# A change to a kernel

A Trainium2 kernel in raw Bass. Each change is traced through the code before it is run; then its result is given, and at the end why.

## The inputs

From the reference program:

~~~python
D_MODEL = 1024
BATCH = 1
SEQ = 256
DEPTH = 2
N_MIXERS = 4
D_FF = 2816
MEM_LEN = 256
X_HEADS = 4
X_HEAD_DIM = 128
X_WIDTH = X_HEADS * X_HEAD_DIM
POOL_WINDOWS = (2, 4, 8, 16)
POOL_GROUPS = len(POOL_WINDOWS)
POOL_GROUP_DIM = D_MODEL // POOL_GROUPS
DIFF_HEAD_DIM = 64
DIFF_HEADS = D_MODEL // (2 * DIFF_HEAD_DIM)
DIFF_QK = DIFF_HEADS * 2 * DIFF_HEAD_DIM
DIFF_V = DIFF_HEADS * 2 * DIFF_HEAD_DIM
Q_BLOCK = 128
MLSTM_HEADS = 4
MLSTM_HEAD_DIM = D_MODEL // MLSTM_HEADS
MLSTM_CONV = 4
MLSTM_CHUNK = 64
GLA_HEADS = 4
GLA_KEY_DIM = D_MODEL // 2 // GLA_HEADS
GLA_VALUE_DIM = D_MODEL // GLA_HEADS
GLA_GATE_RANK = 16
GLA_TAU = 16.0
GLA_CHUNK = 64
NORM_EPS = 1e-6
SUBLN_EPS = 1e-5
POOL_IN = D_MODEL + X_WIDTH
DIFF_IN = 2 * DIFF_QK + DIFF_V + X_WIDTH
MLSTM_IN = 4 * D_MODEL + 2 * MLSTM_HEADS + X_WIDTH
GLA_IN = 2 * GLA_HEADS * GLA_KEY_DIM + 2 * D_MODEL + GLA_GATE_RANK + X_WIDTH
MIX_OUT = D_MODEL + X_WIDTH
DEPTH_2 = 1
N_MEM = 256
NEG_INF = -1e30
def setup_inputs(seed=0):
    out = dict(first_inputs(seed))
    for name, value in second_inputs(seed + 1).items():
        if name != "x":
            out[name + "_2"] = value
    return out
def setup_inputs(seed=0):
    import zlib
    import numpy as np
    out = dict(_drawn_inputs(seed))
    spreads = {}
    factors = {'mem_norm_g': 5.274, 'diff_norm_g': 3.784}
    for name, (base, spread) in spreads.items():
        noise = np.random.default_rng([zlib.crc32(name.encode()), seed]).standard_normal(out[name].shape)
        drawn = base * np.exp(spread * noise) if base else spread * noise
        out[name] = __import__('jax').numpy.asarray(drawn.astype(out[name].dtype))
    for name, factor in factors.items():
        out[name] = (out[name] * factor).astype(out[name].dtype)
    return out
~~~

## The kernel

This version passes the check below. Parts that the changes do not touch are left out, as marked.

~~~python
import math
from contextlib import ExitStack
import numpy as np
import concourse.bass as bass
from concourse import mybir
F32 = mybir.dt.float32
F32R = mybir.dt.float32r
ALU = mybir.AluOpType
ACT = mybir.ActivationFunctionType
AX = mybir.AxisListType
P = 128
D = 1024
S = 256
KT = D // P
D_FF = 2816
MID_TILES = D_FF // P
CHUNK = 2048
POOL_WINDOWS = (2, 4, 8, 16)
RAW = 3
RING = 3
COLS = CHUNK // KT
PAIRS = MID_TILES // 2
MEM_TILE = 0
# ... lines 24 to 46 left out
        at, width = TABLES[name]
# ... lines 48 to 59 left out
        half = rot // 2
        perm = np.zeros((P, P))
        cos, sin = np.ones((P, S)), np.zeros((P, S))
        for base in (0, 64):
# ... lines 64 to 87 left out
class Plan:
# ... lines 89 to 91 left out
        self.bank_reader = []
        self.values = 0
        self.c = self.e = self.read = self.m = self.y = self.j = self.u = self.aux = 0
        self.acts = 0
# ... lines 96 to 110 left out
        self.mem = 0
# ... lines 112 to 118 left out
    def chunk(self, kind, source, amid=None, **k):
        self.chunks.append(source)
        item = dict(k, kind=kind, c=self.c, opened=amid is not None)
        if amid:
            self.add("open", chunk=item)
            amid()
        self.items.append(item)
        self.c += 1
        return item
# ... lines 128 to 149 left out
        for half in range(2):
# ... lines 151 to 162 left out
        it = self.add("prep", gain=gain, resid=resid, first=self.acts, acts_free=self.acts_users,
                      x_new=self.x_new, y=self.y, y_chunk=self.y_chunk, x_turned=self.x_turned, n=self.stat,
                      double=double, wait=wait)
# ... lines 166 to 187 left out
    def down(self, source_name, idx, pairs, mid=None):
# ... lines 189 to 201 left out
    def up(self, source, p):
        for k_half in range(2):
            self.chunk("up", (*source, "gate_up", (p, k_half)), k_half=k_half, e=self.e, m=self.m + p, of="x",
                       acts=self.acts, free=self.bank_free(2), early_half=self.early_half)
# ... lines 206 to 214 left out
        self.early_half = False
        self.used("x")
        for t in range(2):
            self.bank_reader.append(("mid_done", 2 * (self.m + p) + t + 1))
# ... lines 219 to 229 stand in the diff
                          last=(p == PAIRS - 1), mid=m, j=self.acc_j, acc_taken=self.acc_taken, turn=None,
                          moved=m + 1 if p == PAIRS - 2 else None)
        return item
    def ffn(self, up, down, idx, between=()):
# ... lines 234 to 239 left out
                between.pop(0)()
        for p in range(PAIRS - 2, PAIRS):
            self.last_down = self.ffn_down((down, idx), p)
        self.m += PAIRS
# ... lines 244 to 253 stand in the diff
                       of=of, acts=self.acts if of == "x" else self.mem, free=self.bank_free(2))
            self.used(of)
            if between and k_half == 0:
                between()
        if dest == "rg":
            for t in range(2):
                self.bank_reader.append(("gated", t + 1))
            self.e += 2
        else:
            for _ in range(2):
                self.values += 1
                self.bank_reader.append(("values_read", self.values))
            self.e += 2
    def ticks(self, groups):
# ... lines 268 to 271 left out
        while todo or weighed or to_turn or to_show or put_out:
# ... lines 273 to 280 left out
            to_weigh, turned = [], None
# ... lines 282 to 371 left out
        self.base = pl.hn
# ... lines 373 to 416 left out
    def downs(slot, name, idx, pairs, between=None):
        for n, _ in enumerate(pl.down(name, idx, pairs, slot)):
# ... lines 419 to 439 left out
    slot = slots(ticks)
# ... lines 441 to 470 left out
    for _ in down:
# ... lines 472 to 484 left out
    slot = slots(ticks, norms)
    def query(pair, mid=slot):
        pl.project(w, pair * COLS, "q", 2 * pair, mid=mid,
                   factors=[2.0 ** (h + 1) * 64 ** -0.5 for h in (2 * pair, 2 * pair + 1)])
    def key(pair, mid=slot):
# ... lines 490 to 537 left out
    slot = slots(ticks, norms)
    def roped_slot(dest, at, which, read, units=()):
# ... lines 540 to 589 left out
    slot = slots(ticks)
# ... lines 591 to 613 left out
def lay_out_chunk(inputs, source, out):
    name, idx, how, at = source
# ... lines 616 to 620 left out
    elif how == "half":
        k_half, col = at
        v = w.reshape(2, 4, P, -1)[k_half][:, :, col:col + 512]
        out.reshape(P, 4, 512)[...] = v.transpose(1, 0, 2)
    elif how == "cols":
        v = w.reshape(KT, P, -1)[:, :, at:at + COLS].transpose(1, 0, 2)
        out.reshape(P, KT, COLS)[...] = v
# ... lines 628 to 632 left out
        out.reshape(P, 2, D)[...] = v
    else:
        out.reshape(P, 8, COLS)[...] = w.reshape(8, P, COLS).transpose(1, 0, 2)
def build(nc, A, plan):
    items = plan.items
    N = plan.c
    assert len(plan.chunks) == N
    with ExitStack() as ctx:
        def sb(name, shape, dt=F32):
            return ctx.enter_context(nc.sbuf_tensor(name, shape, dt))
        def sem(name):
            return ctx.enter_context(nc.semaphore(name))
        raw = sb("raw", [P, RAW, CHUNK])
# ... lines 646 to 655 stand in the diff
        obuf = sb("obuf", [P, KT, S])
        sq = sb("sq", [P, KT, S])
        four = sb("four", [P, 4, 512])
        masked = sb("masked", [P, 2, 384])
        grow = sb("grow", [P, D])
        rb = sb("rb", [P, 2, S])
        stats = sb("stats", [P, 22])
        head_stats = sb("head_stats", [P, 4, 10])
        small = sb("small", [P, 3, 8])
        lam = sb("lam", [P, 12])
        vecs = sb("vecs", [P, N_VECS])
        both_g = sb("both_g", [P, KT])
# ... lines 668 to 675 left out
        PAD = 16
        padded = work[:, 0:KT * (S + PAD)].rearrange("p (k t) -> p k t", t=S + PAD)
        shifted = [work[:, 2176 + 544 * n:2176 + 544 * (n + 1)].rearrange("p (k t) -> p k t", t=S + PAD)
                   for n in range(2)]
        dests = {"q": q_t, "k": k_t, "xq": obuf[:, 4:8], "mem_k": mem_k[:]}
# ... lines 681 to 683 left out
        mem_base = {"mem": MEM_TILE, "mem2": 4}
# ... lines 685 to 700 left out
        rb_of = {"x": rb[:, 0], "mem": rb[:, 1]}
# ... lines 702 to 714 left out
        prod_bank = [ctx.enter_context(nc.psum_tensor(f"prod{b}", [P, 512], F32)) for b in range(2)]
        aux = ctx.enter_context(nc.psum_tensor("aux", [P, 512], F32))
        o_bank = ctx.enter_context(nc.psum_tensor("o_bank", [P, 2, S], F32))
        acc = [b[:] for b in acc_bank]
        prod_flat = [b[:] for b in prod_bank]
        prod = [b[:].rearrange("p (a b) -> p a b", a=2) for b in prod_bank]
        score = acc[0:2]
        def turned_tokens(t, kt):
            bank = (acc[t], acc[t + 2], aux[:], o_bank[:].rearrange("p a b -> p (a b)"))[kt // 2]
# ... lines 724 to 735 left out
        mem_loaded = sem("mem_loaded")
        mem_tok_loaded = sem("mem_tok_loaded")
        gain_row_loaded = sem("gain_row_loaded")
        hi_done = sem("hi_done")
# ... lines 740 to 745 stand in the diff
        silu_done = sem("silu_done")
        mid_done = sem("mid_done")
        blocks_turned = sem("blocks_turned")
        early_blocks_moved = sem("early_blocks_moved")
# ... lines 750 to 758 left out
        acts_lo = sem("acts_lo")
        mem_hi = sem("mem_hi")
        mem_lo = sem("mem_lo")
# ... lines 762 to 767 left out
        rb_done = sem("rb_done")
# ... lines 769 to 774 left out
        turned = sem("turned")
        turned_read = sem("turned_read")
        o_done = sem("o_done")
# ... lines 778 to 786 left out
        lam_part = sem("lam_part")
        dve_step = sem("dve_step")
        stored = sem("stored")
# ... lines 790 to 796 stand in the diff
            return score[j % 2]
        def turned_at(unit):
            return aux[:] if unit["late"] else acc[2]
        def output_at(unit):
            if unit["out_tiles"] == 2 or unit["half"] == 0:
                return o_bank[:].rearrange("p a b -> p (a b)")
# ... lines 803 to 808 stand in the diff
        def up_bank(it, t):
            return acc[2 + t] if it["c"] in (2, 3) else prod_flat[(it["e"] + t) % 2]
        moved = mid_moved_to.rearrange("p (a t n j) -> p n t a j", a=4, t=2, n=2)
        def mid_parts(m):
            tile = mid_tile(m)
            return [mix[:, tile:tile + 2] for mix in (mix_h, mix_l)]
# ... lines 815 to 828 left out
        def bcast(ap, n):
            return ap.unsqueeze(1).broadcast_to([P, n, S])
        @block.sync
        def _(sp):
# ... lines 833 to 844 left out
            for c in range(RAW, N + RAW):
                if c < N:
                    sp.wait_ge(lo_done, c - RAW + 1)
# ... lines 848 to 854 left out
            for n, b in enumerate(BY_TOKENS):
                t, cols = piece(b)
# ... lines 857 to 860 left out
        def _(pool):
# ... lines 862 to 887 left out
            for it in items:
# ... lines 889 to 907 left out
                elif kind == "load_mem2":
                    pool.wait_ge(chunk_used, it["c"])
                    pool.dma_start(mem_tok, A["mem2"]).then_inc(mem_tok_loaded, 16)
# ... lines 911 to 927 left out
        def _(pe):
            seen = {"x": 0, "mem": 0, "mem2": 0}
            pending, late_half = [], []
            def piece_ready(c, k):
                if k < 3:
                    pe.wait_ge(piece_lo, 3 * c + k + 1)
                else:
                    pe.wait_ge(lo_done, c + 1)
            def column_passes(out, slot, a, moving_hi, moving_lo, first, last):
                wh, wl = w_hi[:, slot, a:a + P], w_lo[:, slot, a:a + P]
                pe.matmul(out, wh, moving_hi, start=first, stop=False, skip_group_check=True)
                pe.matmul(out, wh, moving_lo, start=False, stop=False, skip_group_check=True)
                return pe.matmul(out, wl, moving_hi, start=False, stop=last, skip_group_check=True)
            def token_passes(out, slot, a, still_hi, still_lo, first, last, early=None):
                wh, wl = w_hi[:, slot, a:a + 512], w_lo[:, slot, a:a + 512]
                pe.matmul(out, still_hi, wh, start=first, stop=False, skip_group_check=True)
                pe.matmul(out, still_hi, wl, start=False, stop=False, skip_group_check=True)
                if early:
                    pe.wait_ge(early_lo, early)
# ... lines 947 to 954 stand in the diff
                    bank = acc[2 * h + j]
                    for i in range(2):
                        kt = 4 * h + 2 * j + i
                        for t in range(2):
                            mm = pe.transpose(bank[:, i * S + t * P:i * S + (t + 1) * P],
                                              x[:, t, kt * P:(kt + 1) * P], ident)
                    mm.then_inc(x_turned, 1)
            def turn_tokens(it, t):
                pe.wait_ge(x_new, it["x_new"] + 2 * t + 2)
                reader(pe, it["aux_reader"])
                reader(pe, it["o_free"])
                for n in range(4):
                    for i in range(2):
                        kt = 2 * n + i
                        mm = pe.transpose(turned_tokens(t, kt), x[:, t, kt * P:(kt + 1) * P], ident)
                    mm.then_inc(x_turned, 1)
            def turn_pending():
                while pending:
                    it, half = pending.pop(0)
                    if it["kind"] == "prep_halves":
                        turn_tokens(it, half)
                    else:
                        turn_half(it, half)
            def turn_mid(it):
                pe.wait_ge(mid_done, 2 * it["m"] + 2)
                reader(pe, it["aux_reader"])
                for n in range(2):
                    for t in range(2):
                        mm = pe.transpose(aux[:, n * S + t * P:n * S + (t + 1) * P],
# ... lines 984 to 1007 stand in the diff
                        reader(pe, it["free"][t])
                    for k in range(4):
                        kt = 4 * k_half + k
# ... lines 1011 to 1014 left out
                        elif seen[of] < it["acts"] and (t == 0 or it.get("early_half")):
                            pe.wait_ge(lo_done_of, it["acts"] - KT + kt + 1)
                        if it["c"] in (1, 2) and t == 0:
                            piece_ready(it["c"], k)
                        mm = token_passes(up_bank(it, t), slot, k * 512, hi[:, base + kt, tokens(t)],
# ... lines 1020 to 1022 left out
                    if t == 0:
                        if k_half:
                            mm.then_inc(half_done, 1)
                        if not it.get("early_half"):
                            turn_pending()
                if 1 in parts:
                    if k_half:
                        seen[of] = it["acts"]
                    mm.then_inc(chunk_used, 1)
# ... lines 1032 to 1036 left out
            def down_chunk(it, parts):
                slot = it["c"] % RING
                order = BY_TOKENS if it.get("by_tokens") else range(4)
                for n, b in [(n, order[n]) for part in parts for n in (2 * part, 2 * part + 1)]:
# ... lines 1041 to 1043 left out
                    if b == 2 and it["c"] == 6:
                        pe.wait_ge(mid_done, 4)
                    for i, (high, low) in enumerate(down_tiles(it)):
                        mm = token_passes(acc[b], slot, i * D + 512 * (b // 2), high[:, tokens(t)], low[:, tokens(t)],
                                          it["first"] and i == 0, it["last"] and i == 1)
                    if it["last"] and n < 3:
                        mm.then_inc(acc_done, 1)
                    if n == 3:
                        mm.then_inc(chunk_used, 1)
# ... lines 1053 to 1062 left out
            def group_chunk(it):
                pe.wait_ge(acts_lo, it["acts"])
                for g in range(4):
                    if g < 2:
                        reader(pe, it["free"][g])
                    elif g == 2:
                        reader(pe, it["aux_reader"])
                    for half in range(2):
                        for n in range(2):
                            mm = column_passes(group_bank(it, g)[:, half], it["c"] % RING,
                                               (2 * g + n) * COLS + half * P, acts_h[:, 2 * g + n],
                                               acts_l[:, 2 * g + n], n == 0, n == 1)
                    mm.then_inc(group_done if g < 3 else chunk_used, 1)
                seen["x"] = it["acts"]
# ... lines 1077 to 1083 stand in the diff
                        if "mid" in it:
                            pe.wait_ge(mid_lo, it["mid"] + 1)
                        else:
                            pe.wait_ge(mixed, it["mixed"])
                        if it["first"]:
                            free_accumulators(it)
                if it["kind"] == "cols":
                    columns_chunk(it, parts)
                elif it["kind"] == "group":
                    group_chunk(it)
                elif it["kind"] == "down":
                    down_chunk(it, parts)
                else:
                    tokens_chunk(it, parts)
            def scores(it):
                for unit, comp, j in it["S"]:
                    pe.wait_ge(prod_read, unit["need"])
# ... lines 1101 to 1109 left out
                for t in range(2):
                    for unit, comp, j in it["S"]:
# ... lines 1112 to 1114 left out
                        bank = score_at(j)
                        if unit["table"] == "decay":
                            at, width = ((0, 256), (256, 128))[t]
                            mm = pe.matmul(bank[:, at:at + width], dests[k][r0:r1, kt, t * P:(t + 1) * P],
                                           dests[q][r0:r1, qt, S - width:S], start=True, stop=True)
                        else:
                            at, width = unit["shape"][t]
                            for n in range(unit["tiles"]):
                                mm = pe.matmul(bank[:, at:at + width], dests[q][r0:r1, qt + n, t * P:(t + 1) * P],
# ... lines 1124 to 1127 left out
            def turn_weights(it):
                unit, j = it["T"]
                pe.wait_ge(weights_done, unit["t"])
                bank = turned_at(unit)
# ... lines 1132 to 1138 left out
                for m in range(2):
                    for t, (at, width) in enumerate(unit["shape"]):
                        if m * P < width:
                            mm = pe.transpose(bank[:, out:out + P], p_slots[j % 3][:, at + m * P:at + (m + 1) * P],
# ... lines 1143 to 1201 left out
            for it in items:
# ... lines 1203 to 1230 left out
                elif kind == "spread":
                    pe.wait_ge(rstd_done, it["stat"])
                    reader(pe, it["aux_reader"])
                    for t in range(2):
                        mm = pe.matmul(aux[:, t * P:(t + 1) * P], rstd[it["slot"]][:, t:t + 1].broadcast_to([P, P]),
                                       ident, start=True, stop=True)
                    mm.then_inc(aux_done, 1)
                elif kind == "tick":
                    tick(it)
                elif kind == "rope" and it["which"] == "ret":
                    pe.wait_ge(prod_read, it["read"])
# ... lines 1242 to 1245 left out
                elif kind == "head_turn":
                    pe.wait_ge(hn_scaled, it["scaled"])
                    reader(pe, it["aux_reader"])
                    for h in range(2):
                        for t in range(2):
                            mm = pe.transpose(aux[:, h * S + t * P:h * S + (t + 1) * P], hn_on[:, h, t], ident)
                    mm.then_inc(aux_done, 1)
        @block.scalar
        def _(act):
            state = {"split": 0, "target": RING}
            def split(c):
                act.wait_ge(raw_loaded[c % RAW], 16 * (c // RAW))
                if c >= RING:
                    act.wait_ge(chunk_used, c - RING + 1)
                act.copy(w_hi[:, c % RING], raw[:, c % RAW]).then_inc(hi_done, 1)
# ... lines 1261 to 1265 left out
            def square(source, b, n, fresh=None):
                fresh = b == 0 if fresh is None else fresh
                t, cols = piece(b)
                if fresh and n >= 2:
# ... lines 1270 to 1275 stand in the diff
                for n in range(2):
                    ins = act.copy(in_blocks(mid_parts(m)[0][:, n]), moved[:, n])
                ins.then_inc(mid_hi, 1)
            def acts_pair(it, bank):
                act.wait_ge(x_turned, it["x_turned"] + bank + 1)
                for i in range(2):
                    kt = 2 * bank + i
                    act.activation(acts_h[:, kt], acc[bank][:, i * S:(i + 1) * S], ACT.Copy,
                                   scale=gain_col(it["gain"], kt)).then_inc(acts_hi, 1)
            def split_piece(c, k):
                act.wait_ge(piece_loaded[c][k], 16)
                act.copy(w_hi[:, c, quarter(k)], raw[:, c, quarter(k)]).then_inc(hi_done if k == 3 else piece_hi, 1)
            act.wait_ge(ready, 1)
            act.activation(mem_v[:, 1, 0:1], mem_v[:, 0, 0:1], ACT.Silu)
            act.wait_ge(vecs_loaded, 16)
            for it in items:
# ... lines 1292 to 1297 stand in the diff
                    if kind == "down" and it.get("moved") is not None:
                        act.wait_ge(chunk_used, it["c"])
                        moved_high(it["moved"])
                    if kind == "rows_half" and it["k_half"] and it["dest"] == "rg":
                        act.wait_ge(rstd_done, it["stat"])
                        for t in range(2):
                            if t:
                                act.wait_ge(chunk_used, it["c"] + 1)
                            else:
                                act.wait_ge(half_done, it["half"])
                            act.activation(rg[:, t], prod_flat[(it["e"] + t) % 2], ACT.Silu,
                                           scale=rstd["x"][:, t:t + 1]).then_inc(gated, 1)
                    elif kind == "rows_half" and it["k_half"]:
                        act.wait_ge(rstd_done, it["stat"])
                        r = rstd["x" if it["of"] == "x" else "mem"]
                        for t in range(2):
                            if t:
                                act.wait_ge(chunk_used, it["c"] + 1)
                            else:
                                act.wait_ge(half_done, it["half"])
                            act.activation(tok_dests[it["dest"]][:, t, it["at"]:it["at"] + 512],
                                           prod_flat[(it["e"] + t) % 2], ACT.Copy,
                                           scale=r[:, t:t + 1]).then_inc(values_read, 1)
                    elif kind == "up" and it["k_half"]:
# ... lines 1322 to 1324 left out
                        for t in range(2):
                            if t:
                                act.wait_ge(chunk_used, it["c"] + 1)
                            else:
                                act.wait_ge(half_done, it["half"])
                            m = it["m"]
                            if m:
                                act.wait_ge(mid_done, 2 * m + t - 1)
                            act.activation(gate_s[:, t], up_bank(it, t)[:, 0:S], ACT.Silu,
# ... lines 1334 to 1339 stand in the diff
                                act.wait_ge(group_done, g + 1)
                            else:
                                act.wait_ge(chunk_used, it["c"] + 1)
                            for half in range(2):
                                act.activation(mix_h[:, 2 * g + half], group_bank(it, g)[:, half], ACT.Copy,
                                               scale=gain_col("pool_scale", 2 * g + half)).then_inc(mix_hi, 1)
                    state["target"] = it["c"] + 1 + RING
                elif kind == "turn_mid":
                    act.wait_ge(aux_done, it["aux"] + 1)
                    act.copy(mid_parts(it["m"])[0].rearrange("p a b -> p (a b)"), aux[:]).then_inc(mid_hi, 1)
                elif kind == "first_prep":
                    for kt in range(KT):
# ... lines 1352 to 1359 left out
                    for b in range(4):
                        t, cols = piece(b)
                        ins = square(x[:, t, cols], b, 0)
                    ins.then_inc(squared, 1)
                elif kind == "prep":
                    flush(state["target"] - 1)
                    act.wait_ge(chunk_used, it["acts_free"])
                    act.wait_ge(acts_lo, it["first"])
                    for b in (0, 1):
                        act.wait_ge(x_new, it["x_new"] + b + 1)
                        t, cols = piece(b)
# ... lines 1371 to 1373 left out
                    for b in (2, 3):
                        act.wait_ge(x_new, it["x_new"] + b + 1)
                        t, cols = piece(b)
                        ins = square(x[:, t, cols], b, it["n"])
                        if b == 2 and it["resid"] != "post":
                            flush()
                    ins.then_inc(squared, 1)
                    acts_pair(it, 2)
                    acts_pair(it, 3)
                elif kind == "second_squares":
                    for b in range(4):
                        act.wait_ge(xf_done, b + 1)
                        t, cols = piece(b)
                        ins = square(x[:, t, cols], b, it["n"])
# ... lines 1388 to 1425 left out
                    for kt, tile in zip(it["kts"], it["tiles"]):
                        act.activation(mix_h[:, tile], mem_sources[it["source"]][:, kt], ACT.Copy,
                                       scale=gain_col(it["gain"], kt)).then_inc(mem_hi, 1)
# ... lines 1429 to 1481 left out
        def _(dve):
# ... lines 1483 to 1503 left out
            def lo_pair(it, bank):
                dve.wait_ge(acts_hi, it["first"] + 2 * bank + 2)
                for i in range(2):
                    kt = 2 * bank + i
                    dve.scalar_tensor_tensor(out=acts_l[:, kt], in0=acc[bank][:, i * S:(i + 1) * S],
                                             scalar=gain_col(it["gain"], kt), in1=acts_h[:, kt].bitcast(F32),
                                             op0=ALU.mult, op1=ALU.subtract).then_inc(acts_lo, 1)
            def moved_low(m):
                high, low = mid_parts(m)
                dve.wait_ge(mid_hi, m + 1)
                for n in range(2):
                    ins = dve.tensor_tensor(in_blocks(low[:, n]), moved[:, n], in_blocks(high[:, n].bitcast(F32)),
                                            ALU.subtract)
                ins.then_inc(mid_lo, 1)
            def add_piece(it, b):
                t, cols = piece(b)
                if it["resid"] == "post":
                    dve.scalar_tensor_tensor(out=x[:, t, cols], in0=ybuf[:, t, cols], scalar=rstd["y"][:, t:t + 1],
                                             in1=x[:, t, cols], op0=ALU.mult, op1=ALU.add).then_inc(x_new, 1)
# ... lines 1523 to 1525 left out
                else:
                    dve.wait_ge(chunk_used, it["y_chunk"])
                dve.scalar_tensor_tensor(out=x[:, t, cols], in0=acc[b], scalar=it["resid"], in1=x[:, t, cols],
                                         op0=ALU.mult, op1=ALU.add).then_inc(x_new, 1)
            def scaled_output(it, n):
                b = BY_TOKENS[n]
                t, cols = piece(b)
                dve.wait_ge(y_squared, it["y_copied"] + n + 1)
                dve.tensor_tensor(ybuf[:, t, cols], acc[b], grow[:, cols], ALU.mult).then_inc(y_copied, 1)
            def add_half(it, t):
                dve.wait_ge(rstd_done, it["n"] - 1 + t)
                dve.wait_ge(y_copied, it["y_copied"] + 2 * t + 2)
                for b in (t, t + 2):
                    cols = piece(b)[1]
                    dve.scalar_tensor_tensor(out=x[:, t, cols], in0=ybuf[:, t, cols], scalar=rstd["y"][:, t:t + 1],
                                             in1=x[:, t, cols], op0=ALU.mult, op1=ALU.add).then_inc(x_new, 1)
            def lo_half(it, t, hi_done_of, first, lo_done_of):
                for kt in range(KT):
                    if kt % 2 == 0:
                        dve.wait_ge(hi_done_of, first + kt + 2)
                    dve.scalar_tensor_tensor(out=acts_l[:, kt, tokens(t)], in0=turned_tokens(t, kt),
# ... lines 1547 to 1552 stand in the diff
                    dve.wait_ge(score_done, unit["scored"][comp])
                    reader(dve, unit["slot_free"])
                    dve.tensor_tensor(p[:, 0:S + P], score_at(j)[:, 0:S + P],
                                      table("decay")[:, unit["head"] * 384:(unit["head"] + 1) * 384],
                                      ALU.mult).then_inc(decayed, 1)
                elif unit["out"] != "norm":
                    dve.wait_ge(exp_done, unit["max_n"][comp])
                    own(dve.reciprocal(small[:, j % 3, 6:8], small[:, j % 3, 4:6]))
                    for t, (at, width) in enumerate(unit["shape"]):
                        ins = dve.tensor_scalar(p[:, at:at + width], p[:, at:at + width], small[:, j % 3, 6 + t:7 + t],
                                                None, ALU.mult)
                    ins.then_inc(weights_done, 1)
                elif comp:
# ... lines 1566 to 1573 left out
                    for t, (at, width) in enumerate(unit["shape"]):
                        ins = dve.scalar_tensor_tensor(
                            out=p[:, at:at + width], in0=p[:, at:at + width], scalar=small[:, j % 3, 2 + t:3 + t],
                            in1=p_slots[(j - 1) % 3][:, at:at + width], op0=ALU.mult, op1=ALU.add)
                    ins.then_inc(weights_done, 1)
            def tick(it):
                for unit, comp, j in it["F"]:
                    weights(unit, comp, j)
                for unit in it["L"]:
                    dve.wait_ge(o_hi, unit["o_hi"])
                    for n in range(unit["out_tiles"]):
                        dve.tensor_tensor(mix_l[:, unit["tile"] + n], output_at(unit)[:, n * S:(n + 1) * S],
                                          mix_h[:, unit["tile"] + n].bitcast(F32), ALU.subtract).then_inc(mixed, 1)
                for unit, comp, j in it["S"]:
# ... lines 1588 to 1594 left out
                    else:
                        for t, (at, width) in enumerate(unit["shape"]):
                            ins = dve.tensor_tensor_reduce(
# ... lines 1598 to 1600 left out
                        ins.then_inc(max_done, 1)
            dve.wait_ge(vecs_loaded, 16)
            own(dve.tensor_tensor(both_g[:], vecs[:, GAIN["final_norm_g"]:GAIN["final_norm_g"] + KT],
                                  vecs[:, GAIN["g_pre_mix"]:GAIN["g_pre_mix"] + KT], ALU.mult))
            for it in items:
# ... lines 1606 to 1611 stand in the diff
                        flush(state["target"] - 1 if kind == "down" and it["turn"] else None)
                    c = it["c"]
                    if kind == "down" and it.get("moved") is not None:
                        moved_low(it["moved"])
                    if kind == "up" and it["k_half"]:
# ... lines 1617 to 1620 left out
                        for t in range(2):
                            dve.wait_ge(silu_done, 2 * m + t + 1)
                            if it["turned"] and t == 0:
                                dve.wait_ge(aux_done, it["turned"])
# ... lines 1625 to 1628 left out
                            dve.scalar_tensor_tensor(out=out, in0=up, scalar=rstd["x"][:, t:t + 1], in1=gate,
                                                     op0=ALU.mult, op1=ALU.mult).then_inc(mid_done, 1)
                        if m in plan.moves:
                            dve.wait_ge(mid_done, 2 * m + 2)
                            dve.transpose(mid_blocks, four[:, 1, :]).then_inc(blocks_turned, 1)
# ... lines 1634 to 1656 stand in the diff
                                tile = 2 * g + half
                                dve.wait_ge(mix_hi, it["mix_hi"] + 2 * g + 2)
                                dve.scalar_tensor_tensor(
                                    out=mix_l[:, tile], in0=group_bank(it, g)[:, half],
                                    scalar=gain_col("pool_scale", tile), in1=mix_h[:, tile].bitcast(F32),
                                    op0=ALU.mult, op1=ALU.subtract).then_inc(mixed, 1)
                    state["target"] = c + 1 + RING
                elif kind == "turn_mid":
                    high, low = [part.rearrange("p a b -> p (a b)") for part in mid_parts(it["m"])]
                    dve.wait_ge(mid_hi, it["m"] + 1)
                    dve.tensor_tensor(low, aux[:], high.bitcast(F32), ALU.subtract).then_inc(mid_lo, 1)
                elif kind == "first_prep":
                    for kt in range(KT):
                        dve.wait_ge(acts_hi, kt + 1)
                        dve.scalar_tensor_tensor(out=acts_l[:, kt], in0=q_t[:, kt], scalar=gain_col(it["gain"], kt),
                                                 in1=acts_h[:, kt].bitcast(F32), op0=ALU.mult, op1=ALU.subtract
                                                 ).then_inc(acts_lo, 1)
# ... lines 1674 to 1693 left out
                elif kind == "second_squares":
                    dve.wait_ge(gain_row_loaded, 16)
                    dve.wait_ge(x_turned, it["x_turned"])
                    for b in range(4):
                        t, cols = piece(b)
# ... lines 1699 to 1720 left out
                    for n, (kt, tile) in enumerate(zip(it["kts"], it["tiles"])):
                        dve.wait_ge(mem_hi, it["first"] + n + 1)
                        dve.scalar_tensor_tensor(out=mix_l[:, tile], in0=mem_sources[it["source"]][:, kt],
                                                 scalar=gain_col(it["gain"], kt), in1=mix_h[:, tile].bitcast(F32),
                                                 op0=ALU.mult, op1=ALU.subtract).then_inc(mem_lo, 1)
# ... lines 1726 to 1831 left out
    for it in plan.items:
        kind = it["kind"]
# ... lines 1834 to 1923 left out
        if kind in ("up", "rows_half"):
# ... lines 1925 to 1934 left out
        if kind in ("cols", "rows_half", "group", "up"):
# ... lines 1936 to 1944 left out
    for n, source in enumerate(plan.chunks):
# ... lines 1946 to 1948 left out
    gains.update(mem_norm_g=inputs["mem_norm_g"], pool_scale=inputs["pool_scale"][0],
                 final_norm_g=inputs["final_norm_g"])
# ... lines 1951 to 1968 left out
~~~

## The check

Each version is built for the chip and then run in the instruction-level simulator with its race detector on. The run must end, and the outputs must be finite and agree with the reference within bounds. A version can fail by a data race, a semaphore race, a deadlock, NaN or inf, wrong values, a read of memory that it has not written, or a refusal by the build. The simulator fills memory that was never written with NaN and refuses most reads of bytes that still belong to an earlier tile.

## Change 1, to the kernel above

~~~diff
--- before.py
+++ after.py
@@ -219,11 +219,6 @@
         self.e += 2
     def bank_free(self, n):
         return [self.bank_reader[e - 2] if e >= 2 else None for e in range(self.e, self.e + n)]
-    def to_read(self, n):
-        for _ in range(n):
-            self.read += 1
-            self.bank_reader.append(("prod_read", self.read))
-        self.e += n
     def ffn_down(self, source, p):
         m = self.m + p
         item = self.chunk("down", (*source, "block_rows" if by_blocks(m) else "rows", p), first=(p == 0),
@@ -244,10 +239,14 @@
         self.y += 3
         self.y_chunk = self.c
     def project(self, source, col, dest, at, of="x", mid=None, factors=None):
-        self.chunk("cols", (*source, "cols", col), mid, dest=dest, at=at, of=of, e=self.e, factors=factors,
-                   acts=self.acts if of == "x" else self.mem, free=self.bank_free(1))
+        assert self.e % 2 == 0
+        self.chunk("cols", (*source, "cols", col), mid, dest=dest, at=at, of=of, n=self.read, factors=factors,
+                   acts=self.acts if of == "x" else self.mem, free=self.bank_free(2))
         self.used(of)
-        self.to_read(1)
+        self.read += 1
+        for half in range(2):
+            self.bank_reader.append(("halves_read", 2 * self.read - 1 + half))
+        self.e += 2
     def project_tokens(self, source, col, dest, at, of="x", mid=None, between=None):
         for k_half in range(2):
             self.chunk("rows_half", (*source, "half", (k_half, col)), mid, e=self.e, k_half=k_half, dest=dest, at=at,
@@ -646,10 +645,10 @@
         w_hi = sb("w_hi", [P, RING, CHUNK], F32R)
         w_lo = sb("w_lo", [P, RING, CHUNK], F32R)
         x = sb("x_res", [P, 2, D])
-        acts_h = sb("acts_h", [P, KT, S], F32R)
-        acts_l = sb("acts_l", [P, KT, S], F32R)
-        mix_h = sb("mix_h", [P, 12, S], F32R)
-        mix_l = sb("mix_l", [P, 12, S], F32R)
+        acts = sb("acts", [P, 2, KT, S], F32R)
+        acts_h, acts_l = acts[:, 0], acts[:, 1]
+        mix = sb("mix", [P, 2, 12, S], F32R)
+        mix_h, mix_l = mix[:, 0], mix[:, 1]
         mem_k = sb("mem_k", [P, KT, S])
         mem_v = sb("mem_v", [P, 2, D])
         work = sb("work", [P, 3 * KT * S])
@@ -740,6 +739,9 @@
         lo_done = sem("lo_done")
         chunk_used = sem("chunk_used")
         half_done = sem("half_done")
+        correction_out = sem("correction_out")
+        features_done = sem("features_done")
+        halves_read = sem("halves_read")
         group_done = sem("group_done")
         prod_read = sem("prod_read")
         values_read = sem("values_read")
@@ -790,7 +792,7 @@
         by_name = {"acts_lo": acts_lo, "y_copied": y_copied, "exp_done": exp_done, "decayed": decayed,
                    "max_done": max_done, "hn_scaled": hn_scaled, "roped": roped, "mixed": mixed, "gated": gated,
                    "turned_read": turned_read, "rb_done": rb_done, "mid_lo": mid_lo, "aux_done": aux_done,
-                   "prod_read": prod_read, "values_read": values_read, "mid_done": mid_done, "turned": turned, "o_done": o_done}
+                   "halves_read": halves_read, "values_read": values_read, "mid_done": mid_done, "turned": turned, "o_done": o_done}
         def score_at(j):
             if j in plan.late_steps:
                 return prod_flat[0]
@@ -803,6 +805,10 @@
             return prod_flat[1] if unit["late_v"] else acc[3]
         def group_bank(it, g):
             return (prod[it["e"] % 2], prod[(it["e"] + 1) % 2], aux[:].rearrange("p (a b) -> p a b", a=2), o_bank)[g]
+        def feature_out(it, half):
+            if it["dest"] == "u":
+                return padded[:, it["at"] + half, PAD:PAD + S]
+            return dests[it["dest"]][:, it["at"] + half]
         def reader(engine, told):
             if told:
                 engine.wait_ge(by_name[told[0]], told[1])
@@ -947,8 +953,8 @@
                 return pe.matmul(out, still_lo, wh, start=False, stop=last, skip_group_check=True)
             def operand(of):
                 if of == "x":
-                    return acts_lo, acts_h, acts_l, 0
-                return mem_lo, mix_h, mix_l, mem_base[of]
+                    return acts_lo, acts_h, acts_l, acts, 0
+                return mem_lo, mix_h, mix_l, mix, mem_base[of]
             def turn_half(it, h):
                 pe.wait_ge(x_new, it["x_new"] + 2 * h + 2)
                 for j in range(2):
@@ -984,24 +990,43 @@
                                           mid_tok[it["m"] % 2][:, t, tokens(n)], ident)
                 mm.then_inc(aux_done, 1)
             def columns_chunk(it, parts):
-                lo_done_of, hi, lo, base = operand(it["of"])
-                slot, bank = it["c"] % RING, prod[it["e"] % 2]
-                if 0 in parts:
-                    reader(pe, it["free"][0])
-                for kt in [kt for part in parts for kt in range(4 * part, 4 * part + 4)]:
-                    if seen[it["of"]] < it["acts"]:
-                        pe.wait_ge(lo_done_of, it["acts"] if it["of"] == "mem2" else it["acts"] - KT + kt + 1)
+                lo_done_of, hi, _, both, base = operand(it["of"])
+                slot, c = it["c"] % RING, it["c"]
+                fresh = seen[it["of"]] < it["acts"]
+                def high_passes(half, kts):
+                    if kts[0] == 0:
+                        reader(pe, it["free"][half])
+                    for kt in kts:
+                        if fresh and half == 0:
+                            pe.wait_ge(lo_done_of, it["acts"] if it["of"] == "mem2" else it["acts"] - KT + kt + 1)
+                        at = kt * COLS + half * P
+                        pe.matmul(prod[half], w_hi[:, slot, at:at + P], both[:, :, base + kt], start=kt == 0,
+                                       stop=False, skip_group_check=True)
+                def low_passes(half):
+                    if half == 0:
+                        pe.wait_ge(lo_done, c + 1)
+                    for kt in range(KT):
+                        at = kt * COLS + half * P
+                        mm = pe.matmul(prod[half][:, 0], w_lo[:, slot, at:at + P], hi[:, base + kt], start=False,
+                                       stop=kt == KT - 1, skip_group_check=True)
+                    mm.then_inc(chunk_used if half else features_done, 1)
+                if fresh:
+                    assert parts == (0, 1)
+                    for kts in (range(0, 2), range(2, 4), range(4, 8)):
+                        for half in range(2):
+                            high_passes(half, kts)
+                        turn_pending()
                     for half in range(2):
-                        mm = column_passes(bank[:, half], slot, kt * COLS + half * P, hi[:, base + kt],
-                                           lo[:, base + kt], kt == 0 and half == 0, kt == KT - 1)
-                    if kt == 1:
+                        low_passes(half)
+                    seen[it["of"]] = it["acts"]
+                else:
+                    for half in parts:
+                        high_passes(half, range(KT))
+                        low_passes(half)
                         turn_pending()
-                if 1 in parts:
-                    seen[it["of"]] = it["acts"]
-                    mm.then_inc(chunk_used, 1)
             def tokens_chunk(it, parts):
                 of = it["of"]
-                lo_done_of, hi, lo, base = operand(of)
+                lo_done_of, hi, lo, _, base = operand(of)
                 slot, k_half = it["c"] % RING, it["k_half"]
                 for t in parts:
                     if k_half == 0 and it["c"] != 2:
@@ -1077,7 +1102,7 @@
             def chunk(it, parts):
                 if 0 in parts:
                     if it["c"] >= RAW:
-                        pe.wait_ge(lo_done, it["c"] + 1)
+                        pe.wait_ge(hi_done if it["kind"] == "cols" else lo_done, it["c"] + 1)
                     for told in it["late_readers"]:
                         reader(pe, told)
                     if it["kind"] == "down":
@@ -1270,6 +1295,12 @@
                     act.wait_ge(rstd_done, n - 1)
                 return act.activation(unread[b], source, ACT.Square, scale=D ** -0.5,
                                       accum_out=ss[n % 2][:, t, b // 2:b // 2 + 1])
+            def correction(it, half):
+                if half:
+                    act.wait_ge(chunk_used, it["c"] + 1)
+                else:
+                    act.wait_ge(features_done, it["n"] + 1)
+                act.copy(feature_out(it, half), prod[half][:, 1]).then_inc(correction_out, 1)
             def moved_high(m):
                 act.wait_ge(early_blocks_moved, 128 * plan.moves[m])
                 act.wait_ge(late_blocks_moved, 128 * plan.moves[m])
@@ -1292,6 +1323,8 @@
                 kind = it["kind"]
                 if kind in ("open", "hi"):
                     flush()
+                    if kind == "open" and it["chunk"]["kind"] == "cols":
+                        correction(it["chunk"], 0)
                 elif kind in ("up", "cols", "rows_half", "down", "group"):
                     if kind != "up" or not it["early_half"]:
                         flush()
@@ -1334,6 +1367,10 @@
                                            scale=rstd["x"][:, t:t + 1]).then_inc(silu_done, 1)
                         if it["early_half"]:
                             flush()
+                    elif kind == "cols":
+                        if not it["opened"]:
+                            correction(it, 0)
+                        correction(it, 1)
                     elif kind == "group":
                         for g in range(4):
                             if g < 3:
@@ -1547,6 +1584,21 @@
                                              scalar=gain_col(it["gain"], kt),
                                              in1=acts_h[:, kt, tokens(t)].bitcast(F32), op0=ALU.mult,
                                              op1=ALU.subtract).then_inc(lo_done_of, 1)
+            def feature_half(it, half):
+                out, n = feature_out(it, half), 2 * it["n"] + half + 1
+                dve.wait_ge(correction_out, n)
+                dve.tensor_tensor(out, prod[half][:, 0], out, ALU.add).then_inc(halves_read, 1)
+                dve.wait_ge(halves_read, n)
+                r, factors = rb_of["x" if it["of"] == "x" else "mem"], it["factors"]
+                if half == 0:
+                    dve.wait_ge(rb_done, it["rb"])
+                if factors:
+                    ins = dve.scalar_tensor_tensor(out=out, in0=out, scalar=factors[half], in1=r, op0=ALU.mult,
+                                                   op1=ALU.mult)
+                else:
+                    ins = dve.tensor_tensor(out, out, r, ALU.mult)
+                if half:
+                    ins.then_inc(prod_read, 1)
             def weights(unit, comp, j):
                 p = p_slots[j % 3]
                 if unit["table"] == "decay":
@@ -1606,6 +1658,8 @@
                 kind = it["kind"]
                 if kind == "open":
                     flush()
+                    if it["chunk"]["kind"] == "cols":
+                        feature_half(it["chunk"], 0)
                 elif kind in ("up", "cols", "rows_half", "down", "group"):
                     early = kind == "up" and it["early_half"]
                     if not early:
@@ -1634,23 +1688,9 @@
                         if early:
                             flush()
                     elif kind == "cols":
-                        dve.wait_ge(rb_done, it["rb"])
-                        dve.wait_ge(chunk_used, c + 1)
-                        if it["dest"] == "u":
-                            out = padded[:, it["at"]:it["at"] + 2, PAD:PAD + S]
-                        else:
-                            out = dests[it["dest"]][:, it["at"]:it["at"] + 2]
-                        r, factors = rb_of["x" if it["of"] == "x" else "mem"], it["factors"]
-                        if not factors:
-                            dve.tensor_tensor(out, prod[it["e"] % 2], bcast(r, 2), ALU.mult).then_inc(prod_read, 1)
-                        elif factors[0] == factors[1]:
-                            dve.scalar_tensor_tensor(out=out, in0=prod[it["e"] % 2], scalar=factors[0], in1=bcast(r, 2),
-                                                     op0=ALU.mult, op1=ALU.mult).then_inc(prod_read, 1)
-                        else:
-                            for n in range(2):
-                                ins = dve.scalar_tensor_tensor(out=out[:, n], in0=prod[it["e"] % 2][:, n],
-                                                               scalar=factors[n], in1=r, op0=ALU.mult, op1=ALU.mult)
-                            ins.then_inc(prod_read, 1)
+                        if not it["opened"]:
+                            feature_half(it, 0)
+                        feature_half(it, 1)
                     elif kind == "group":
                         for g in range(4):
                             for half in range(2):
~~~

### Trace

1. Hunks in order.
- Plan: `to_read` goes. `project` asserts `self.e % 2 == 0`, stores `n=self.read`, asks for `bank_free(2)`, adds two `("halves_read", …)` readers, `self.e += 2`.
- Memory: `acts_h`/`acts_l` become halves of one `acts`; likewise `mix`.
- Semaphores: `correction_out`, `features_done`, `halves_read`; `by_name` swaps `prod_read` for `halves_read`.
- `feature_out` names one destination tile.
- PE: `operand` returns five values; `columns_chunk` is rewritten over `prod[0]` and `prod[1]`; `tokens_chunk` unpacks five; `chunk` waits `hi_done` for "cols".
- ACT: `correction` copies `prod[half][:, 1]` to the destination, from "open" or "cols".
- DVE: `feature_half` adds, then scales; the old "cols" arm goes.

2. Space and views. Old acts tiles: 2 × 8 × 256 × 4 = 16,384 bytes per partition; new `acts`: the same. `mix`: 2 × 12 × 256 × 4 = 24,576, the same. Every printed use indexes or bitcasts a slice, such as `acts_h[:, kt].bitcast(F32)`, so the views serve. Dim 0 still steps one partition row.

3. Is the wide matmul legal? `both[:, :, base + kt]` is [128, 2, 256], 512 moving columns; the output `prod[half]` is [128, 2, 256] fp32, 2 KiB, one bank. The Trainium skill (TensorE) allows a 128×512 moving operand, and its PSUM page one bank per output. With `base` = 4 for mem2, tiles run 4 to 11 of 12. Legal.

4. Arithmetic. For kt = 0, `start=True` clears the bank's bits and writes wh·xh to columns 0–255 and wh·xl to 256–511. kt = 1..7 accumulate on both. The low passes add wl·xh over `prod[half][:, 0]` with `start=False`, onto set bits. Column part 1 therefore holds wh·xl, and part 0 the other two terms; their sum is the former three-pass value. In the interleaved fresh order each half owns its own bank, so the `start` of half 1 cannot clear half 0. Part 1 never gets `stop`, but `last_mm` has no hardware effect per the skill's PSUM page, and `skip_group_check=True` is passed.

5. Bank bookkeeping. First cols chunk: `n` = 0; then `read` = 1 and readers `halves_read` 1 and 2. DVE computes `2 * it["n"] + half + 1` = 1 and 2. For the sixth chunk `n` = 5: both sides give 11 and 12. `e` is even, so `bank_free(2)` returns the last readers that `bank_reader` holds for banks 0 and 1, matching `prod[half]` and the `(it["e"] + t) % 2` users. Only DVE increments `halves_read`, which it does on the add, its last PSUM read; ACT's read precedes that through `correction_out`. The next PE write therefore follows both reads.

6. Can ACT or DVE collide with PE in a bank? Half 0 is read after `features_done`, set on the last low pass of half 0; PE then writes `prod[1]`, another bank. Half 1 is read after `chunk_used` reaches c+1, on the last low pass of half 1. ACT and DVE serialise through `correction_out`. In the fresh order, low passes of half 0 follow all high passes of both halves. No overlap is found.

7. Weight waits. PE now waits `hi_done` ≥ c+1 before the high passes and `lo_done` ≥ c+1 only inside `low_passes(0)`. In both orders half 0's low pass precedes half 1's, so half 1 inherits it. The hi slot's reuse waits `chunk_used`, incremented after the last reader. For c < RAW `chunk` skips `hi_done`; the printed early chunks 1 and 2 are token kinds by `piece_ready`, and what chunk 0 is does not appear in printed lines, although `group_chunk` has no other weight wait.

8. Activation waits. Fresh: half 0 at each kt waits `acts - KT + kt + 1`; half 1 follows the same kt range. `turn_pending()` is reached after kt 1 of both halves, as before, so waits for kt 4 onward follow the transposes they depend on. `seen` is set afterwards.

9. The open path, non-fresh. PE does `high_passes(0)` and `low_passes(0)` in part 0, half 1 in part 1. Does DVE block before supplying `lo_done`? At "open" it runs `flush()` first; after chunk c−1 the target is c+3, which covers c. ACT also flushes before `correction`. The flush of chunk c+2 needs c−1 used, which PE has already finished. No cycle through the splits.

10. Can a fresh chunk be opened? `assert parts == (0, 1)` would then stop the build. The callers are left out, but `def query(pair, mid=slot)` and `def key(pair, mid=slot)` leave room for `mid=None` on the first. Which calls pass it is not printed; nothing printed fires the assert.

11. `rb_done` moved forward. For an opened chunk DVE waits `it["rb"]` at "open", ahead of the amid work. If the "spread" that feeds `rb` lay in that amid, DVE would wait for something behind it. A fresh unopened x chunk already waits `rb` at its own item. Where a token chunk clears freshness first, the deciding order lies in left-out lines. `it["rb"]` is a field of the same dict, read at build time after planning; its assignment is not printed.

12. ACT is a new writer of the destinations. Who else holds those bytes? For x, `features_done` follows every `acts_lo`, so the reads of `q_t` by "first_prep" on ACT and DVE are done. Earlier PE readers precede on the in-order matmul queue. For later chunks DVE's `lo_done` stands between. ACT's copy is then ordered with DVE by `correction_out`. Readers elsewhere still wait `prod_read`, incremented on half 1's scaling, once per chunk; half 0's scaling is earlier on the strict-FIFO DVE queue. Aliases of `obuf` in unseen lines cannot be checked.

13. Read after write on DVE: the add raises `halves_read`, then `dve.wait_ge(halves_read, n)` precedes the in-place scaling. The add has one PSUM input and one SBUF input, which is legal. The first read of `out` follows ACT's write of the same tile through the same `feature_out`. `factors[half]` keeps the per-head factor that `factors[n]` gave.

14. Leftover names. `prod_read` is dropped from `by_name`, and the only printed appender of that name was `to_read`, also removed. The semaphore itself still serves `unit["need"]` and rope's `it["read"]`, with unchanged counts.

15. Weighing. No printed line gives a fault. The riskiest new access is ACT's write of the destination before DVE's scaling; `act.wait_ge(features_done, it["n"] + 1)` with `dve.wait_ge(correction_out, n)` closes it. The residual risks are the early `rb_done` wait (a hang) and the assert on fresh chunks, both resting on unseen callers. The forecast is a pass.

Verdict before the run: it passes the check (chance of passing: 77 in 100).

### Result

The version passed the check. It also gave the right result on a Trainium2 chip.

## Why change 1 passed

A near version failed with a data race:

~~~text
PsumBankConflict: PSUM bank conflict (core 0): Activation READ(prod0) and the earlier PE WRITE(prod0) both use PSUM bank 4, partitions 0-31, and nothing orders them: the earlier instruction is PE instruction #856 and engine Activation is only synchronized with PE instructions through #844.
Prior Instruction I-2701 :  PE Matmult out=[dt.float32@prod0_set:[[512, 128], [1, 256]]] in=[dt.float32r@mix_set+1792:[[6144, 128], [1, 256]], dt.float32r@w_lo_set+1792:[[6144, 128], [1, 128]]] start_tensor_calc=False stop_tensor_calc=True tile_size=(128, 128) tile_position=(0, 0)  update:S[features_done]++1
[cut]
~~~

From that version to this one:

~~~diff
--- before.py
+++ after.py
@@ -740,5 +740,4 @@
         chunk_used = sem("chunk_used")
         half_done = sem("half_done")
-        correction_done = sem("correction_done")
         correction_out = sem("correction_out")
         features_done = sem("features_done")
@@ -1002,8 +1001,6 @@
                             pe.wait_ge(lo_done_of, it["acts"] if it["of"] == "mem2" else it["acts"] - KT + kt + 1)
                         at = kt * COLS + half * P
-                        mm = pe.matmul(prod[half], w_hi[:, slot, at:at + P], both[:, :, base + kt], start=kt == 0,
+                        pe.matmul(prod[half], w_hi[:, slot, at:at + P], both[:, :, base + kt], start=kt == 0,
                                        stop=False, skip_group_check=True)
-                    if kts[-1] == KT - 1:
-                        mm.then_inc(correction_done, 1)
                 def low_passes(half):
                     if half == 0:
@@ -1300,5 +1297,8 @@
                                       accum_out=ss[n % 2][:, t, b // 2:b // 2 + 1])
             def correction(it, half):
-                act.wait_ge(correction_done, 2 * it["n"] + half + 1)
+                if half:
+                    act.wait_ge(chunk_used, it["c"] + 1)
+                else:
+                    act.wait_ge(features_done, it["n"] + 1)
                 act.copy(feature_out(it, half), prod[half][:, 1]).then_inc(correction_out, 1)
             def moved_high(m):
@@ -1587,8 +1587,4 @@
             def feature_half(it, half):
                 out, n = feature_out(it, half), 2 * it["n"] + half + 1
-                if half:
-                    dve.wait_ge(chunk_used, it["c"] + 1)
-                else:
-                    dve.wait_ge(features_done, it["n"] + 1)
                 dve.wait_ge(correction_out, n)
                 dve.tensor_tensor(out, prod[half][:, 0], out, ALU.add).then_inc(halves_read, 1)
~~~

The easiest place to break is the moment ACT reads `prod[half][:, 1]`. That column part is final once the high passes end, but PE still writes `prod[half][:, 0]`, in the same bank, during `low_passes`. The rule, from the message and the Trainium skill's PSUM page, is that engines are kept apart by bank and quadrant, not by address.

What keeps it right is the wait in `correction`: `act.wait_ge(features_done, it["n"] + 1)` for half 0 and `act.wait_ge(chunk_used, it["c"] + 1)` for half 1. Both semaphores are incremented by the last low pass of their half, `mm.then_inc(chunk_used if half else features_done, 1)`, so PE has left the bank.

The near version waited on `correction_done`, incremented after the last high pass. Its run shows the result: an Activation read of prod0 against PE instruction #856, a matmul from `w_lo_set` writing [1, 256] columns and updating `features_done`, with Activation synchronized only through #844. The gap of 12 fits the fresh order: after half 0's last high pass, which incremented `correction_done`, come the four high passes of half 1 over `range(4, 8)` and the eight low passes of half 0, the last of which is #856.

DVE's own two waits could go because its wait on `correction_out` follows ACT's copy, which follows those semaphores.

The trace in hindsight. The forecast was right. Step 6 decided it: it tied ACT's read to `features_done` and `chunk_used` on the last low passes, and noted that the other half uses another bank. Step 15 ranked a different access as riskiest, "ACT's write of the destination before DVE's scaling", though it quoted the same closing wait; the near version failed on the PSUM read instead. The pass settles the open doubts for the simulated run: the fresh-chunk assert in step 10, the early `rb_done` wait in step 11, and the aliases in step 12. Those steps, and chunk 0's kind in step 7, rested on left-out lines.

To carry over. When a matmul group is split so that one column part of a PSUM bank finishes early, check that another engine's read is ordered against the remaining PE writes to the same bank and quadrant, not only against those to the columns it reads.
